# Two-branch multi-head attention layer with output projection and LayerNorm

A Trainium2 kernel in raw Bass, and a series of changes to it. Each change is traced through the code, then its result is given.

The kernel projects `x` through seven column groups of `w_in`, using sums of high and low f32r parts, and then runs two attention branches of 32 units each (4 row blocks by 8 heads). For a unit u, PE computes `scores(u)`, DVE masks, ACT applies `exp_unit(u)`, PE transposes `T_LAG` steps later, ACT copies the result to `probsT`, and PE multiplies by the values `PV_LAG` steps later. Transposes of probabilities and of gated outputs share two PSUM banks in the order of the list `slots`. The gated outputs are then multiplied by `w_out`, the residual is added, and LayerNorm gives `out`. Each engine has its own instruction stream, SBUF tensors sit at fixed and partly overlapping offsets, and semaphore counts alone order the engines.

## The inputs

The reference program's inputs, by name, type and shape:

~~~text
x: float32 [1, 512, 1024]
positions: int32 [1, 512]
w_in: float32 [1, 1024, 3272]
q_norm_g: float32 [1, 256]
w_uq: float32 [1, 256, 768]
kv_norm_g: float32 [1, 128]
w_ukv: float32 [1, 128, 1024]
w_out: float32 [1, 1024, 1024]
ln_g: float32 [1, 1024]
ln_b: float32 [1, 1024]
~~~

## The kernel

This version passes the check below. Parts that the changes do not touch are left out, as marked.

~~~python
import numpy as np
import concourse.bass as bass
from concourse import mybir
from contextlib import ExitStack
P = 128
SEQ, D_MODEL = 512, 1024
TT = SEQ // P
KT = D_MODEL // P
A_HEADS, A_DIM = 8, 64
A_WIDTH = A_HEADS * A_DIM
IDX_HEADS, IDX_DIM = 8, 32
TOP_K = min(256, SEQ // 4)
B_HEADS, NOPE, ROPE_D, V_DIM = 8, 64, 32, 64
B_QK = NOPE + ROPE_D
Q_LORA, KV_LORA = 256, 128
QL_T = Q_LORA // P
ALPHA = 2 ** 0.25
LN_EPS, RMS_EPS = 1e-5, 1e-6
BANK = 512
FREQ_A, FREQ_B = A_DIM // 2, ROPE_D // 2
NFREQ = FREQ_A + FREQ_B
NEG = -3.0e38
TAKEN = -3.3e38
def build(nc, x, xT, positions, freqs, w_in, q_norm_g, w_uq, kv_norm_g, w_ukv, w_out, ln_g, ln_b, out):
    f32, f32r, i32 = mybir.dt.float32, mybir.dt.float32r, mybir.dt.int32
    ACT, ALU = mybir.ActivationFunctionType, mybir.AluOpType
    c0 = 4 * A_WIDTH
    N_IDX = IDX_HEADS * IDX_DIM + IDX_DIM + IDX_HEADS
    N_LAT = Q_LORA + KV_LORA + ROPE_D
    GROUPS = [(c0, N_IDX), (c0 + N_IDX, N_LAT), (0, BANK), (A_WIDTH, BANK), (2 * A_WIDTH, BANK),
              (3 * A_WIDTH, BANK), (c0 + N_IDX + N_LAT, BANK)]
    G_IDX, G_LAT, G_Q, G_K, G_V, G_GA, G_GB = range(7)
    NG = len(GROUPS)
# ... lines 34 to 36 left out
    w_out_v = w_out.rearrange("(k p) (s c) -> p k s c", p=P, s=2)
    LOADS = [(w_in_v[:, 2 * q:2 * q + 2, c:c + n], n) for c, n in GROUPS for q in range(KT // 2)]
    C_UQN = 2 * len(LOADS)
    LOADS.append((w_uq_v[:, :, 0:B_HEADS * NOPE], B_HEADS * NOPE))
    C_UQP = 2 * len(LOADS)
    LOADS.append((w_uq_v[:, :, B_HEADS * NOPE:B_HEADS * B_QK], B_HEADS * ROPE_D))
    C_UKN = 2 * len(LOADS)
    C_UKV = C_UKN + 1
    LOADS.append((w_ukv_v, BANK))
    C_OUT = 2 * len(LOADS)
    LOADS += [(w_out_v[:, k], BANK) for k in range(KT)]
    NCHUNK = 2 * len(LOADS)
    RING = 8
    RPAIR = RING // 2
    def width(c):
        return LOADS[c // 2][1]
    ORDER = [3, 2, 1, 0]
    HEADS = A_HEADS
    NU_A = TT * HEADS
    NU = 2 * NU_A
    NPASS = 2 * TT
    def unit(u):
        v, h = divmod(u, HEADS)
        m = ORDER[v % TT]
        return v, m, h, (m + 1) * P
    O_AFTER = [NU_A + HEADS * (i + 1) + OT_AT - T_LAG for i in range(TT - 1)] + [NU]
    slots = []
    for u in range(NU + 1):
        if u < NU:
            slots.append(u)
        for i in range(TT):
            for b in range(2):
                if u == O_AFTER[i] + b * (i < TT - 1):
                    slots.append((i, b))
    OUT_AT = [NU_A + HEADS * (i + 1) + OT_AT + 2 for i in range(TT)]
    PIECES = [[slice(0, BANK), slice(BANK, D_MODEL)]] * (TT - 1) + [[slice(0, BANK), slice(BANK, BANK + BANK // 2),
                                                                    slice(BANK + BANK // 2, D_MODEL)]]
    slot_of = {x: n for n, x in enumerate(slots)}
    base = -(-nc.sbuf_base // 64) * 64
    def sb(name, kib, shape, dt=f32):
        return nc.alloc_sbuf_tensor_at(name, shape, dt, offset=base + int(kib * 1024))
    x_hi = sb("x_hi", 0, [P, KT, SEQ], f32r)
    x_lo = sb("x_lo", 16, [P, KT, SEQ], f32r)
    qbT = sb("qbT", 0, [B_QK, B_HEADS, SEQ])
    kaT_swap = sb("kaT_swap", 178, [P, A_HEADS, SEQ], f32r)
    wo_lo_a = sb("wo_lo_a", 178, [P, KT // 2, 2, BANK], f32r)
    w_hi = sb("w_hi", 32, [P, RING, BANK], f32r)
    w_lo = sb("w_lo", 48, [P, RING, BANK], f32r)
    wo_hi = sb("wo_hi", 32, [P, KT, 2, BANK], f32r)
    w_raw = sb("w_raw", 64, [P, RING, BANK])
    qpe_tok = sb("qpe_tok", 76, [P, TT, B_HEADS * ROPE_D])
    x_res = sb("x_res", 64, [P, 2, D_MODEL])
    lng = sb("lng", 72, [P, D_MODEL])
    lnb = sb("lnb", 76, [P, D_MODEL])
    iqT = sb("iqT", 80, [P, IDX_HEADS, SEQ - P], f32r)
    ikT = sb("ikT", 92, [P, SEQ], f32r)
    latT_hi = sb("latT_hi", 80, [P, QL_T + 1, SEQ], f32r)
    latT_lo = sb("latT_lo", 86, [P, QL_T + 1, SEQ], f32r)
    oT0 = sb("oT0", 80, [P, 2, KT, P], f32r)
    o_norm = sb("o_norm", 92, [P, A_WIDTH])
    tmp = sb("tmp", 94, [P, 2, BANK])
    y = sb("y", 94, [P, D_MODEL])
    y_last = sb("y_last", 0, [P, D_MODEL])
    x_raw = sb("x_raw", 98, [P, KT, SEQ])
    iq_st = sb("iq_st", 98, [P, TT - 1, IDX_HEADS, 4, IDX_DIM])
    ik_st = sb("ik_st", 110, [P, TT, 4, IDX_DIM])
    kaT = sb("kaT", 98, [P, A_HEADS, SEQ], f32r)
    wo_lo_b = sb("wo_lo_b", 98, [P, KT // 2, 2, BANK], f32r)
    q_tok = sb("q_tok", 114, [P, TT, A_WIDTH])
    k_tok = sb("k_tok", 122, [P, TT, A_WIDTH])
    kbT = sb("kbT", 114, [B_QK, B_HEADS, SEQ])
    relu = sb("relu", 130, [P, 4, BANK])
    q_tmp = sb("q_tmp", 130, [P, 2, BANK])
    vb = sb("vb", 130, [P, TT, B_HEADS * V_DIM])
    idx_tok = sb("idx_tok", 138, [P, TT, N_IDX])
    lat_tok = sb("lat_tok", 143, [P, TT, N_LAT])
    gate = sb("gate", 138, [P, TT, D_MODEL])
    warm = sb("warm", 154, [P, P])
    va = sb("va", 154, [P, TT, A_WIDTH])
    qaT = sb("qaT", 162, [P, A_HEADS, SEQ], f32r)
    oT1 = sb("oT1", 162, [P, 2, KT, P], f32r)
    probs = sb("probs", 16, [P, NPROBS, BANK])
# ... lines 119 to 128 left out
    def wo_lo(k, half):
        return (wo_lo_a if k < KT // 2 else wo_lo_b)[:, k % (KT // 2), half]
    def y_of(i):
        return y_last if i == TT - 1 else y
    SCORE_AT = {1: 0, 2: 2 * P, 3: 5 * P}
    at = 0
    def col(n):
        nonlocal at
        at += n
        return small[:, at - n:at]
# ... lines 139 to 141 left out
    top8 = col(8 * (TT - 1))
    neg_max, row_sum, rinv = col(8), col(NU), col(HEADS)
    stats, aggr, rstd = col(24), col(3), col(1)
    minus_half, unused = col(2 * TT), col(1)
    with ExitStack() as ctx:
        ps = ctx.enter_context(nc.psum_tensor("ps", [P, 8, BANK], f32))
        acc, side = ps[:, 0:4], ps[:, 4:8]
        ps_o, ps_y, ps_s, ps_pT = ps[:, 0:2], ps[:, 2:4], ps[:, 4:6], ps[:, 6:8]
        def sem(name):
            return ctx.enter_context(nc.semaphore(name))
# ... lines 152 to 154 left out
        xres_loaded = [sem(f"xres_loaded{i}") for i in range(2)]
        kaT_swapped, kpe_copied, stored = sem("kaT_swapped"), sem("kpe_copied"), sem("stored")
        const_ready = sem("const_ready")
        x_hi_ready, x_lo_ready = sem("x_hi_ready"), sem("x_lo_ready")
        w_hi_ready, w_lo_ready = sem("w_hi_ready"), sem("w_lo_ready")
# ... lines 160 to 165 left out
        acc_read = [sem(f"acc_read{i}") for i in range(4)]
        side_read = [sem(f"side_read{i}") for i in range(4)]
        trig_arg_ready, trig_ready = sem("trig_arg_ready"), sem("trig_ready")
        idx_split = sem("idx_split")
# ... lines 170 to 186 left out
        F_IQ, F_IK = 0, 2 * (TT - 1)
        F_LOGIT = F_IK + 1
        F_LAT = F_LOGIT + (TT - 1) * IDX_HEADS
        F_QT = F_LAT + QL_T + 1
        F_KT = F_QT + A_HEADS // 2
        F_END = F_KT + A_HEADS // 2
        A_QPE = NG * TT
        A_QN = A_QPE + TT
        A_KN = A_QN + 4
        A_VB = A_KN + 4
        A_END = A_VB + TT
        A_QPET, A_KPET = A_END + 2, A_END + 6
        def seen(n):
            return 2 * (n // 4)
        def last_seen(fills, bank):
            return seen([n for n in fills if n % 4 == bank][-1]) + 2
        ACC_LAST = [last_seen([*range(A_END), A_QPET, A_QPET + 1, A_KPET], b) for b in range(4)]
        SIDE_LAST = [last_seen(range(F_END), b) for b in range(4)]
        def wait_chunk_used(eng, c):
            g, k = divmod(c, KT)
            if k < KT - 1:
                eng.wait_ge(chunk_used, (KT - 1) * g + k + 1)
            else:
                eng.wait_ge(acc_ready, TT * (g + 1))
        def wait_tok(eng, g, m):
            eng.wait_ge(acc_read[m], 2 * (g + 1))
        def out_ps(i, b):
            bank = (ps_s[:, 0], ps_s[:, 1], ps_o[:, 0])[b] if i == TT - 1 else ps_y[:, b]
            return bank[:, 0:PIECES[i][b].stop - PIECES[i][b].start]
        def wait_wo_hi(eng, j):
            if j < RING:
                eng.wait_ge(wo_hi_ready, j + 1)
            else:
                eng.wait_ge(w_hi_ready, C_OUT + j - RING + 1)
        @block.sync
        def _(sp):
            def load(q):
                if q >= RPAIR and 2 * q < C_OUT + RING:
                    sp.wait_ge(w_lo_ready, 2 * (q - RPAIR) + 2)
                elif q >= RPAIR:
                    sp.wait_ge(w_lo_ready, C_OUT + q - RPAIR - C_OUT // 2 + 1)
                    sp.wait_ge(wo_lo_ready, q - RPAIR - C_OUT // 2 + 1)
                src, n = LOADS[q]
                s = 2 * (q % RPAIR)
                sp.dma_start(w_raw[:, s:s + 2, 0:n], src).then_inc(w_loaded[q % RPAIR], 16)
            xT_v = xT.rearrange("(k p) t -> p k t", p=P)
            for q, (a, b) in enumerate(((0, 1), (1, 2), (2, 4), (4, 6), (6, 8))):
                sp.dma_start(x_raw[:, a:b, :], xT_v[:, a:b, :]).then_inc(x_loaded[q], 16)
                if q >= 2:
                    load(q - 1)
                if q == 2:
                    sp.dma_start(pos_i[:, :], positions).then_inc(pos_loaded, 16)
                    sp.dma_start(freq_sb[:, :], freqs).then_inc(pos_loaded, 16)
            sp.dma_start(gq, q_norm_g).then_inc(norm_g_loaded, 16)
            sp.dma_start(gkv, kv_norm_g).then_inc(norm_g_loaded, 16)
            for q in range(RPAIR, C_OUT // 2):
                load(q)
            for b in range(4):
                sp.wait_ge(side_read[b], SIDE_LAST[b])
            for a in range(2):
                sp.dma_start(kaT_swap[A_DIM * a:A_DIM * (a + 1)].bitcast(f32), kaT[A_DIM * (1 - a):A_DIM * (2 - a)].bitcast(f32)).then_inc(kaT_swapped, 16)
            sp.wait_ge(acc_ready, A_END + 2)
            for q in range(C_OUT // 2, C_OUT // 2 + RPAIR):
                load(q)
            sp.wait_ge(acc_read[2], ACC_LAST[2])
            sp.dma_start(kbT[NOPE:B_QK, 1:B_HEADS, :],
                         kbT[NOPE:B_QK, 0:1, :].broadcast_to([ROPE_D, B_HEADS - 1, SEQ])).then_inc(kpe_copied, 16)
            for q in range(C_OUT // 2 + RPAIR, len(LOADS)):
                load(q)
            sp.wait_ge(w_lo_ready, C_OUT + KT)
            sp.wait_ge(wo_lo_ready, KT)
            sp.dma_start(lng[:, :], ln_g.broadcast_to([P, D_MODEL])).then_inc(ln_loaded, 16)
            sp.dma_start(lnb[:, :], ln_b.broadcast_to([P, D_MODEL])).then_inc(ln_loaded, 16)
            for i in range(2):
                m = ORDER[i]
                sp.dma_start(x_res[:, i, :], x[m * P:(m + 1) * P, :]).then_inc(xres_loaded[i], 16)
            for i, m in enumerate(ORDER):
                for b, cols in enumerate(PIECES[i]):
                    sp.wait_ge(y_ready, 2 * i + b + 1)
                    sp.dma_start(out[m * P:(m + 1) * P, cols], y_of(i)[:, cols]).then_inc(stored, 16)
                if i + 2 < TT:
                    m2 = ORDER[i + 2]
                    sp.dma_start(x_res[:, i, :], x[m2 * P:(m2 + 1) * P, :]).then_inc(xres_loaded[i], 16)
            sp.wait_ge(stored, 16 * sum(len(pieces) for pieces in PIECES))
        @block.gpsimd
        def _(pool):
            pool.memset(warm[:, :], 0.0).then_inc(warm_ready, 1)
            pool.memset(causal[:, :], 0.0).then_inc(const_ready, 1)
            pool.memset(ident[:, :], 0.0).then_inc(const_ready, 1)
            pool.memset(minus_half, -0.5).then_inc(const_ready, 1)
            pool.wait_ge(const_ready, 3)
            pool.affine_select(out=causal[:, :], in_=causal[:, :], compare_op=ALU.is_ge, fill=NEG,
                               base=SEQ - P, pattern=[[-1, SEQ]], channel_multiplier=1).then_inc(const_ready, 1)
            pool.affine_select(out=ident[:, :], in_=ident[:, :], compare_op=ALU.not_equal, fill=1.0,
                               base=0, pattern=[[-1, P]], channel_multiplier=1).then_inc(const_ready, 1)
            def rotate_queries(m):
                wait_tok(pool, G_Q, m)
# ... lines 284 to 286 left out
                src, t1, t2 = (v.rearrange("p (h a f) -> p h a f", a=2, f=FREQ_A)
                               for v in (q_tok[:, m, :], q_tmp[:, 0, :], q_tmp[:, 1, :]))
                cos, sin = (trig[:, j, m, 0:FREQ_A].unsqueeze(1).broadcast_to([P, A_HEADS, FREQ_A]) for j in (1, 0))
                if m > 0:
                    pool.wait_ge(q_rotated, 2 * m)
# ... lines 292 to 297 left out
            for c in range(C_OUT):
# ... lines 299 to 302 left out
                if c == KT * (G_Q + 1) - 1:
                    pool.wait_ge(const_ready, 5)
                    pool.wait_ge(lat_ms_ready, 1)
                    pool.tensor_tensor(lat_r, lat_r, minus_half, ALU.pow).then_inc(lat_rs_ready, 1)
                if c in Q_ROTATE_AT:
                    rotate_queries(Q_ROTATE_AT.index(c))
            for m in range(TT):
# ... lines 310 to 312 left out
                else:
                    pool.wait_ge(qpe_rotated, 2 * m)
                n = B_HEADS * ROPE_D
                src, t1, t2 = (v.rearrange("p (h a f) -> p h a f", a=2, f=FREQ_B)
                               for v in (qpe_tok[:, m, :], tmp[:, 0, 0:n], tmp[:, 1, 0:n]))
                cos, sin = (trig[:, j, m, FREQ_A:NFREQ].unsqueeze(1).broadcast_to([P, B_HEADS, FREQ_B]) for j in (1, 0))
                for a in range(2):
                    pool.tensor_tensor(t1[:, :, a], src[:, :, a], cos, ALU.mult).then_inc(q_step, 1)
# ... lines 321 to 324 left out
            for k in range(KT):
# ... lines 326 to 328 left out
                if k == 0:
                    pool.wait_ge(scores_ready, NU_A)
                pool.tensor_tensor(wo_lo(k, 0), w_raw[:, c % RING, :], wo_hi[:, k, 0], ALU.subtract).then_inc(w_lo_ready, 1)
            for i in range(TT):
                pool.wait_ge(var_ready, i + 1)
                pool.tensor_tensor(rstd, aggr[:, 2:3], minus_half[:, 0:1], ALU.pow).then_inc(rstd_ready, 1)
        @block.scalar
        def _(act):
            act.dma_start(w_raw[:, 0:2, 0:N_IDX], LOADS[0][0]).then_inc(w_loaded[0], 16)
            def split_hi(c):
                n, s = width(c), c % RING
                act.wait_ge(w_loaded[(c // 2) % RPAIR], 16 * (c // 2 // RPAIR + 1))
                if c >= C_OUT:
                    k, half = divmod(c - C_OUT, 2)
                    dst = wo_hi[:, k, half]
                else:
                    dst = w_hi[:, s, 0:n]
                    if c >= RING:
                        wait_chunk_used(act, c - RING)
                act.activation(dst, w_raw[:, s, 0:n], ACT.Copy).then_inc(w_hi_ready, 1)
# ... lines 349 to 364 left out
            def evac_idxT(n):
                act.wait_ge(side_ready, n + 1)
                if n < F_IK:
                    m, quad = divmod(n, 2)
                    dst = iqT[:, 4 * quad:4 * quad + 4, m * P:(m + 1) * P]
                else:
                    dst = ikT[:, :].rearrange("p (a b) -> p a b", a=4)
                act.activation(dst, side[:, n % 4].rearrange("p (a b) -> p a b", a=4), ACT.Copy).then_inc(side_read[n % 4], 2)
            def relu_unit(i):
                n, N = F_LOGIT + i, (2 + i // IDX_HEADS) * P
                act.wait_ge(side_ready, n + 1)
                if i >= 4:
                    act.wait_ge(relu_used, i - 3)
                act.activation(relu[:, i % 4, 0:N], side[:, n % 4, 0:N], ACT.Relu, scale=IDX_DIM ** -0.5).then_inc(side_read[n % 4], 2)
            def evac_lat_hi():
                act.wait_ge(norm_g_loaded, 32)
                for t in range(QL_T + 1):
                    n = F_LAT + t
                    act.wait_ge(side_ready, n + 1)
                    act.activation(latT_hi[:, t, :], side[:, n % 4], ACT.Copy,
                                   scale=gq[:, t:t + 1] if t < QL_T else gkv).then_inc(lat_hi_ready, 1)
            def high_parts(first, i):
                dst, n = (qaT if first == F_QT else kaT), first + i
                act.wait_ge(side_ready, n + 1)
                for a in range(2):
                    rows = slice(A_DIM * a, A_DIM * (a + 1))
                    act.activation(dst[rows, 2 * i + a, :], side[rows, n % 4], ACT.Copy).then_inc(a_hi_ready, 1)
            for g in range(NG):
                nxt = KT * (g + 1)
                for j in range(KT - 1):
# ... lines 395 to 407 left out
                        else:
                            for i in range(4 * (j - 2), 4 * (j - 1)):
                                relu_unit(i)
                    if g == G_GA and j >= QT_AT:
                        high_parts(F_QT, j - QT_AT)
                    if g == G_GB and j >= KT_AT:
                        high_parts(F_KT, j - KT_AT)
                evac_group(g)
                if g == G_Q:
                    for i in range(4 * (KT - 3), 4 * (KT - 2)):
                        relu_unit(i)
                if g == G_V:
                    evac_lat_hi()
                if g == G_GA:
                    for i in range(KT - 1 - QT_AT, A_HEADS // 2):
                        high_parts(F_QT, i)
                if g == G_GB:
                    for i in range(KT - 1 - KT_AT, A_HEADS // 2):
                        high_parts(F_KT, i)
                for c in range(nxt + KT - (2 if g == G_IDX else 1), min(nxt + KT, C_OUT)):
                    split_hi(c)
            act.wait_ge(const_ready, 5)
            act.activation(unused, minus_half[:, 0:1], ACT.Exp)
            for m in range(TT):
                act.wait_ge(acc_ready, A_QPE + m + 1)
                act.activation(qpe_tok[:, m, :], acc[:, m, 0:B_HEADS * ROPE_D], ACT.Copy).then_inc(acc_read[m], 2)
            def evac_qpeT(j):
                quad, r = divmod(j, 2)
                act.wait_ge(acc_ready, A_END + quad + 1)
                ins = act.activation(qbT[NOPE:B_QK, 4 * quad + r, :], ps_y[32 * r:32 * r + 32, quad], ACT.Copy)
                if r == 1:
                    ins.then_inc(acc_read[2 + quad], 1)
            def exp_unit(u):
                N = unit(u)[3]
                act.wait_ge(masked_ready, u + 1)
                act.activation(probs[:, u % NPROBS, 0:N], probs[:, u % NPROBS, 0:N], ACT.Exp, bias=neg_max[:, u % 8:u % 8 + 1],
                               scale=-1.0, accum_out=row_sum[:, u:u + 1]).then_inc(probs_ready, 1)
            for first, dst in ((A_QN, qbT), (A_KN, kbT)):
                for p in range(4):
                    act.wait_ge(acc_ready, first + p + 1)
                    act.activation(dst[0:NOPE, 2 * p, :], acc[0:NOPE, p], ACT.Copy).then_inc(acc_read[p], 1)
                if first == A_QN:
                    for u in range(2):
                        exp_unit(u)
            for m in range(TT):
                act.wait_ge(acc_ready, A_VB + m + 1)
                act.activation(vb[:, m, :], acc[:, m], ACT.Copy).then_inc(acc_read[m], 2)
            def copy_probsT(u):
                N = unit(u)[3]
                act.wait_ge(transposed, slot_of[u] + 1)
                if u >= 3:
                    act.wait_ge(pv_done, u - 2)
                act.activation(probsT[:, u % 3, 0:N], ps_pT[:, slot_of[u] % 2, 0:N], ACT.Copy).then_inc(probsT_copied, 1)
            def copy_oT_hi(i, b):
                n = slot_of[i, b]
                if i >= 2 and b == 0:
                    act.wait_ge(out_ps_ready, 2 * (i - 1))
                act.wait_ge(transposed, n + 1)
                act.activation((oT0, oT1)[i % 2][:, 0, 4 * b:4 * b + 4, :],
                               ps_pT[:, n % 2].rearrange("p (a b) -> p a b", a=4), ACT.Copy).then_inc(oT_hi_ready, 1)
            for u in range(NU + T_LAG):
                if u >= T_LAG:
                    copy_probsT(u - T_LAG)
                i, j = divmod(u - NU_A, HEADS)
                if 0 < i < TT and OT_AT <= j < OT_AT + 2:
                    copy_oT_hi(i - 1, j - OT_AT)
                if 2 <= u < NU:
                    exp_unit(u)
                if 0 <= u - PET_AT - 1 < 4:
                    evac_qpeT(u - PET_AT - 1)
                if u == PET_AT + 7:
                    act.wait_ge(acc_ready, A_END + 3)
                    act.activation(kbT[NOPE:B_QK, 0, :], ps_y[0:ROPE_D, 0], ACT.Copy).then_inc(acc_read[2], 2)
                if 0 <= u - WO_LATE < RING:
                    split_hi(C_OUT + RING + u - WO_LATE)
            for b in range(2):
                copy_oT_hi(TT - 1, b)
        @block.vector
        def _(dve):
            count = [0]
            def step(ins):
                ins.then_inc(dve_step, 1)
                count[0] += 1
                return count[0]
            def after(ins):
                dve.wait_ge(dve_step, step(ins))
            V = nc.vector
            def x_low(k):
                dve.wait_ge(x_loaded[k if k < 2 else 1 + k // 2], 16)
                dve.wait_ge(x_hi_ready, k + 1)
                V.tensor_tensor(x_lo[:, k, :], x_raw[:, k, :], x_hi[:, k, :], ALU.subtract).then_inc(x_lo_ready, 1)
# ... lines 499 to 502 left out
            ROUND = 1.5 * 2 ** 23
# ... lines 504 to 583 left out
            for m in range(TT):
                rope(kpe_tok[:, m, :], lat_tok[:, m, Q_LORA + KV_LORA:N_LAT], m, 1, FREQ_B, FREQ_A)
                dve.sem_inc(kpe_rotated, 1)
            dve.wait_ge(const_ready, 5)
            for i in range((TT - 1) * IDX_HEADS):
                m, h = 1 + i // IDX_HEADS, i % IDX_HEADS
                N = (m + 1) * P
                sc = score[:, SCORE_AT[m]:SCORE_AT[m] + N]
                n = F_LOGIT + i
                dve.wait_ge(side_read[n % 4], seen(n) + 2)
                if h > 0:
                    dve.wait_ge(relu_used, i)
# ... lines 596 to 610 left out
            for t in range(QL_T + 1):
                n = F_LAT + t
                dve.wait_ge(lat_hi_ready, t + 1)
                V.scalar_tensor_tensor(out=latT_lo[:, t, :], in0=side[:, n % 4], scalar=gq[:, t:t + 1] if t < QL_T else gkv,
                                       in1=latT_hi[:, t, :], op0=ALU.mult, op1=ALU.subtract).then_inc(side_read[n % 4], 2)
            for m in range(TT):
                wait_tok(dve, G_K, m)
                rope(k_tok[:, m, :], k_tok[:, m, :], m, A_HEADS, FREQ_A, 0)
                dve.sem_inc(k_rotated, 1)
            for first, dst in ((F_QT, qaT), (F_KT, kaT)):
                for h in range(A_HEADS):
# ... lines 622 to 625 left out
                    if a == 1:
                        ins.then_inc(side_read[n % 4], 2)
            def evac_qpeT(j):
                quad, r = divmod(j, 2)
                dve.wait_ge(acc_ready, A_END + quad + 1)
                ins = V.tensor_copy(qbT[NOPE:B_QK, 4 * quad + 2 + r, :], ps_y[64 + 32 * r:96 + 32 * r, quad])
                if r == 1:
                    ins.then_inc(acc_read[2 + quad], 1)
# ... lines 634 to 653 left out
            def normalise(v):
                dve.wait_ge(pv_done, HEADS * (v + 1))
                after(V.reciprocal(rinv, row_sum[:, HEADS * v:HEADS * (v + 1)]))
                V.tensor_tensor(o_norm[:, :].rearrange("p (h d) -> p h d", h=HEADS),
                                ps_o[:, v % 2].rearrange("p (h d) -> p h d", h=HEADS),
                                rinv.unsqueeze(2).broadcast_to([P, HEADS, A_DIM]), ALU.mult).then_inc(o_ps_read, 1)
            def apply_gate(v):
                m = ORDER[v % TT]
                cols = slice(A_WIDTH * (v // TT), A_WIDTH * (v // TT + 1))
                dve.wait_ge(o_ps_read, v + 1)
                wait_tok(dve, G_GB if v >= TT else G_GA, m)
                V.tensor_tensor(gate[:, m, cols], o_norm[:, :], gate[:, m, cols], ALU.mult).then_inc(o_ready, 1)
            def copy_oT_lo(i, b):
                dst = (oT0, oT1)[i % 2]
                dve.wait_ge(oT_hi_ready, 2 * i + b + 1)
                V.tensor_tensor(dst[:, 1, 4 * b:4 * b + 4, :], ps_pT[:, slot_of[i, b] % 2].rearrange("p (a b) -> p a b", a=4),
                                dst[:, 0, 4 * b:4 * b + 4, :], ALU.subtract).then_inc(oT_lo_ready, 1)
            def wo_high(j):
                c = C_OUT + j
                dve.wait_ge(w_loaded[(c // 2) % RPAIR], 16 * (c // 2 // RPAIR + 1))
                if j == 0:
                    dve.wait_ge(acc_ready, A_END)
                V.tensor_copy(wo_hi[:, j // 2, j % 2], w_raw[:, c % RING, :]).then_inc(wo_hi_ready, 1)
            def wo_low(k):
                c = C_OUT + 2 * k + 1
                dve.wait_ge(w_loaded[(c // 2) % RPAIR], 16 * (c // 2 // RPAIR + 1))
                wait_wo_hi(dve, c - C_OUT)
                if k == 0:
                    dve.wait_ge(scores_ready, NU_A)
                V.tensor_tensor(wo_lo(k, 1), w_raw[:, c % RING, :], wo_hi[:, k, 1], ALU.subtract).then_inc(wo_lo_ready, 1)
            def ln_residual(i, b):
# ... lines 685 to 697 left out
            def ln_stats(i):
                dve.wait_ge(dve_step, count[0])
                after(V.bn_aggr(aggr[:, 0:2], stats[:, 0:12 if i < TT - 1 else 24]))
                V.tensor_scalar(aggr[:, 2:3], aggr[:, 1:2], LN_EPS, None, ALU.add).then_inc(var_ready, 1)
            def ln_centre(i, b):
                cols, v = PIECES[i][b], y_of(i)
                if i == 0 and b == 0:
                    dve.wait_ge(ln_loaded, 32)
                step(V.scalar_tensor_tensor(out=v[:, cols], in0=v[:, cols], scalar=aggr[:, 0:1], in1=lng[:, cols],
                                            op0=ALU.subtract, op1=ALU.mult))
            def ln_scale(i, b):
                cols, v = PIECES[i][b], y_of(i)
                dve.wait_ge(dve_step, count[0])
                dve.wait_ge(rstd_ready, i + 1)
                V.scalar_tensor_tensor(out=v[:, cols], in0=v[:, cols], scalar=rstd, in1=lnb[:, cols],
                                       op0=ALU.mult, op1=ALU.add).then_inc(y_ready, 1)
            def ln_schedule(t):
                u = OUT_AT[t]
                return [(u + 5, lambda: ln_residual(t, 0)), (u + 8, lambda: ln_residual(t, 1)), (u + 9, lambda: ln_stats(t)),
                        (u + 9, lambda: ln_centre(t, 0)), (u + 10, lambda: ln_centre(t, 1)),
                        (u + 10, lambda: ln_scale(t, 0)), (u + 11, lambda: ln_scale(t, 1))]
            for u in range(NU):
# ... lines 720 to 733 left out
                if 0 <= u - WO_LATE - 3 < RING and (u - WO_LATE - 3) % 2 == 0:
                    wo_low(4 + (u - WO_LATE - 3) // 2)
                if 0 < i and OT_AT <= j < OT_AT + 2:
                    copy_oT_lo(i - 1, j - OT_AT)
# ... lines 738 to 741 left out
            for at_u, take in ln_schedule(TT - 3):
                if at_u >= NU:
                    take()
            normalise(NPASS - 1)
# ... lines 746 to 748 left out
            for t in range(TT - 2, TT):
                pieces = range(len(PIECES[t]))
                for b in pieces:
                    ln_residual(t, b)
# ... lines 753 to 758 left out
        def _(pe):
            mm = nc.tensor.matmul
            def products(dst, pairs, start, stop):
                for j, (a, b) in enumerate(pairs):
                    ins = mm(dst, a, b, start=start and j == 0, stop=stop and j == len(pairs) - 1)
                return ins
            def group(g, beside=None):
# ... lines 766 to 797 left out
            def fill(n):
                if n >= 4:
                    pe.wait_ge(side_read[n % 4], seen(n))
                return side[:, n % 4]
            def idx_transposes(n):
                if n == 0:
                    pe.wait_ge(idx_split, TT)
                    pe.wait_ge(const_ready, 5)
                bank = fill(n)
                for j in range(4):
# ... lines 808 to 814 left out
            def idx_logits(i):
                m, h = 1 + i // IDX_HEADS, i % IDX_HEADS
                N = (m + 1) * P
                bank = fill(F_LOGIT + i)
                if i == 0:
                    for n in range(F_IK - 3, F_IK + 1):
                        pe.wait_ge(side_read[n % 4], seen(n) + 2)
                mm(bank[:, 0:N], iqT[:, h, (m - 1) * P:m * P], ikT[:, 0:N], start=True, stop=True).then_inc(side_ready, 1)
            def lat_transposes():
                pe.wait_ge(lat_normed, 2 * TT)
                for t in range(QL_T + 1):
                    bank = fill(F_LAT + t)
                    for m in range(TT):
                        ins = nc.tensor.transpose(bank[:, m * P:(m + 1) * P], lat_tok[:, m, t * P:(t + 1) * P], ident[:, :])
                    ins.then_inc(side_ready, 1)
# ... lines 830 to 839 left out
            def beside(g, k):
# ... lines 841 to 851 left out
                if g == G_GB and k >= KT_AT:
                    a_transposes(F_KT, k - KT_AT)
            pe.wait_ge(warm_ready, 1)
            for _ in range(NWARM):
# ... lines 856 to 858 left out
            def wait_chunk(c):
                pe.wait_ge(w_hi_ready, c + 1)
                pe.wait_ge(w_lo_ready, c + 1)
            for n in range(F_LAT, F_LAT + QL_T + 1):
                pe.wait_ge(side_read[n % 4], seen(n) + 2)
            npe = B_HEADS * ROPE_D
            wait_chunk(C_UQP + 1)
            for m in range(TT):
                pe.wait_ge(acc_read[m], seen(A_QPE + m))
                t0 = slice(m * P, (m + 1) * P)
                for t in range(QL_T):
# ... lines 870 to 873 left out
            for p in range(4):
                pe.wait_ge(acc_read[p], seen(A_QN + p))
                for t in range(QL_T):
                    s, cols = (C_UQN + t) % RING, slice(p * P, (p + 1) * P)
                    ins = products(acc[:, p], ((w_hi[:, s, cols], latT_hi[:, t, :]), (w_hi[:, s, cols], latT_lo[:, t, :]),
                                               (w_lo[:, s, cols], latT_hi[:, t, :])), t == 0, t == QL_T - 1)
                ins.then_inc(acc_ready, 1)
            def scores(u):
                v, m, h, N = unit(u)
                b = u % 2
                if u < 2:
                    pe.wait_ge(side_read[b], SIDE_LAST[b])
                else:
                    pe.wait_ge(masked_ready, u - 1)
                t = slice(m * P, (m + 1) * P)
                if v < TT:
                    if u == 0:
                        for n in range(F_QT, F_END):
                            pe.wait_ge(side_read[n % 4], seen(n) + 2)
                    mm(ps_s[:, b, 0:N], qaT[:, h, t], kaT[:, h, 0:N], start=True, stop=False)
                    if u == 0:
                        pe.wait_ge(kaT_swapped, 32)
                    ins = mm(ps_s[:, b, 0:N], qaT[:, h, t], kaT_swap[:, h, 0:N], start=False, stop=True)
                else:
                    if u == NU_A:
                        for p in range(4):
                            pe.wait_ge(acc_read[p], ACC_LAST[p])
                        pe.wait_ge(kpe_copied, 16)
                    ins = mm(ps_s[:, b, 0:N], qbT[:, h, t], kbT[:, h, 0:N], start=True, stop=True)
                ins.then_inc(scores_ready, 1)
            for u in range(2):
                scores(u)
            wait_chunk(C_UKV)
            for p in range(4):
                pe.wait_ge(acc_read[p], seen(A_KN + p))
                s, cols = C_UKN % RING, slice(p * P, (p + 1) * P)
                products(acc[:, p], ((w_hi[:, s, cols], latT_hi[:, QL_T, :]), (w_hi[:, s, cols], latT_lo[:, QL_T, :]),
                                     (w_lo[:, s, cols], latT_hi[:, QL_T, :])), True, True).then_inc(acc_ready, 1)
            def qpe_transposes():
                pe.wait_ge(qpe_rotated, 2 * TT)
                for quad in range(2):
                    pe.wait_ge(acc_read[2 + quad], seen(A_QPET + quad))
                    for m in range(TT):
                        ins = nc.tensor.transpose(ps_y[:, quad, m * P:(m + 1) * P], qpe_tok[:, m, quad * P:(quad + 1) * P], ident[:, :])
                    ins.then_inc(acc_ready, 1)
            def kpe_transposes():
                pe.wait_ge(kpe_rotated, TT)
                pe.wait_ge(acc_read[2], seen(A_KPET))
                for m in range(TT):
                    ins = nc.tensor.transpose(ps_y[0:ROPE_D, 0, m * P:(m + 1) * P], kpe_tok[:, m, :], ident[:, :])
                ins.then_inc(acc_ready, 1)
            for m in range(TT):
                pe.wait_ge(acc_read[m], seen(A_VB + m))
                s, t0 = C_UKV % RING, slice(m * P, (m + 1) * P)
                products(acc[:, m], ((latT_hi[:, QL_T, t0], w_hi[:, s, :]), (latT_hi[:, QL_T, t0], w_lo[:, s, :]),
                                     (latT_lo[:, QL_T, t0], w_hi[:, s, :])), True, True).then_inc(acc_ready, 1)
            def slot(n):
                if n < 2:
                    pe.wait_ge(side_read[2 + n], SIDE_LAST[2 + n])
                elif isinstance(slots[n - 2], int):
                    pe.wait_ge(probsT_copied, slots[n - 2] + 1)
                else:
                    i, b = slots[n - 2]
                    pe.wait_ge(oT_lo_ready, 2 * i + b + 1)
                return ps_pT[:, n % 2]
            def transposes(u):
                v, m, h, N = unit(u)
                bank = slot(slot_of[u])
                pe.wait_ge(probs_ready, u + 1)
                for j in range(m + 1):
                    ins = nc.tensor.transpose(bank[:, j * P:(j + 1) * P], probs[:, u % NPROBS, j * P:(j + 1) * P], ident[:, :])
                ins.then_inc(transposed, 1)
            def outputs(u):
# ... lines 947 to 957 left out
                for j in range(m + 1):
                    ins = mm(ps_o[:, v % 2, h * A_DIM:(h + 1) * A_DIM], probsT[:, u % 3, j * P:(j + 1) * P],
                             vals[:, j, h * A_DIM:(h + 1) * A_DIM], start=(j == 0), stop=(j == m))
                ins.then_inc(pv_done, 1)
            def o_transposes(i, b):
                m = ORDER[i]
                bank = slot(slot_of[i, b])
                pe.wait_ge(o_ready, TT + i + 1)
                for j in range(4):
                    ins = nc.tensor.transpose(bank[:, j * P:(j + 1) * P], gate[:, m, (4 * b + j) * P:(4 * b + j + 1) * P], ident[:, :])
                ins.then_inc(transposed, 1)
            def out_products(i, a, z):
                last = i == TT - 1
                for n in range(a, z):
                    b, r = divmod(n, 3 * KT)
                    k, j = divmod(r, 3)
                    cols = PIECES[i][b]
                    half, wcols = cols.start // BANK, slice(cols.start % BANK, cols.start % BANK + cols.stop - cols.start)
                    if b == 0 and j == 0 and k in (0, KT // 2):
                        pe.wait_ge(oT_hi_ready, 2 * i + 1 + (k > 0))
                        pe.wait_ge(oT_lo_ready, 2 * i + 1 + (k > 0))
                    if n == 0:
                        if i == 0:
                            pe.wait_ge(w_lo_ready, C_OUT + KT)
                            pe.wait_ge(wo_lo_ready, KT)
                    if r == 0:
                        if last:
                            if b < 2:
                                pe.wait_ge(masked_ready, NU)
                            else:
                                pe.wait_ge(o_ps_read, NPASS - 1)
                        elif i == 0:
                            pe.wait_ge(acc_read[2 + b], ACC_LAST[2 + b])
                        else:
                            pe.wait_ge(out_ps_read, 2 * i - 1 + b)
                    o, w = ((0, wo_hi[:, k, half]), (0, wo_lo(k, half)), (1, wo_hi[:, k, half]))[j]
                    ins = mm(out_ps(i, b), oT[i % 2][:, o, k, :], w[:, wcols], start=(r == 0), stop=(r == 3 * KT - 1))
                    if r == 3 * KT - 1:
                        ins.then_inc(out_ps_ready, 1)
            oT = (oT0, oT1)
            NSTEP = 6 * KT
            per = NSTEP // HEADS
            for u in range(NU + PV_LAG):
                if 2 <= u < NU:
                    scores(u)
                if 0 <= u - T_LAG < NU:
                    transposes(u - T_LAG)
                if u - PV_LAG >= 0:
                    outputs(u - PV_LAG)
                if u == PET_AT:
                    qpe_transposes()
                if u == PET_AT + 6:
                    kpe_transposes()
                i, j = divmod(u - NU_A, HEADS)
                if 0 < i < TT and OT_AT <= j < OT_AT + 2:
                    o_transposes(i - 1, j - OT_AT)
                for t in range(TT - 1):
                    if 0 <= u - OUT_AT[t] < HEADS:
                        out_products(t, per * (u - OUT_AT[t]), per * (u - OUT_AT[t] + 1))
            done = per * (NU + PV_LAG - OUT_AT[TT - 2])
            out_products(TT - 2, done, NSTEP - LAST_STEPS)
            for b in range(2):
                o_transposes(TT - 1, b)
            out_products(TT - 2, NSTEP - LAST_STEPS, NSTEP)
            out_products(TT - 1, 0, 3 * KT * len(PIECES[TT - 1]))
LAST_STEPS = 6
NWARM = 9
T_LAG, PV_LAG = 3, 4
NPROBS = 5
OT_AT = 5
QT_AT, KT_AT = 4, 4
PET_AT = 8
WO_EARLY, WO_LATE = 14, 36
Q_ROTATE_AT = [28, 33, 38, 43]
def kernel(**inputs):
    import concourse.bacc as bacc
    from concourse.bass_utils import run_bass_kernel_spmd
    nc = bacc.Bacc("TRN2", target_bir_lowering=False, num_devices=1)
    a = {n: np.asarray(v) for n, v in inputs.items()}
    uq = a["w_uq"][0].reshape(Q_LORA, B_HEADS, B_QK)
    ukv = a["w_ukv"][0].reshape(KV_LORA, B_HEADS, NOPE + V_DIM)
    def parts(w, n):
        return np.concatenate([w[:, :, :n].reshape(w.shape[0], -1), w[:, :, n:].reshape(w.shape[0], -1)], axis=1)
    freqs = np.concatenate([np.float32(10000.0) ** (-np.arange(0, d, 2, dtype=np.float32) / np.float32(d))
                            for d in (A_DIM, ROPE_D)]).astype(np.float32)
    arrays = {
        "x": a["x"][0],
        "xT": a["x"][0].T,
        "positions": a["positions"][0].reshape(TT, P).T,
        "freqs": np.tile(freqs, (P, 1)),
        "w_in": a["w_in"][0],
        "q_norm_g": a["q_norm_g"][0].reshape(QL_T, P).T,
        "w_uq": parts(uq, NOPE),
        "kv_norm_g": a["kv_norm_g"][0].reshape(1, P).T,
        "w_ukv": parts(ukv, NOPE),
        "w_out": a["w_out"][0],
        "ln_g": a["ln_g"],
        "ln_b": a["ln_b"],
    }
    arrays = {n: np.ascontiguousarray(v) for n, v in arrays.items()}
    aps = {n: nc.dram_tensor(f"in_{n}", v.shape, mybir.dt.from_np(v.dtype), kind="ExternalInput").ap()
           for n, v in arrays.items()}
    out = nc.dram_tensor("out_y", (SEQ, D_MODEL), mybir.dt.float32, kind="ExternalOutput").ap()
    build(nc, out=out, **aps)
    r = run_bass_kernel_spmd(nc, [{f"in_{n}": v for n, v in arrays.items()}], core_ids=[0])
    return r.results[0]["out_y"].reshape(1, SEQ, D_MODEL)
~~~

## The check

Each version is built for the chip and then run in the instruction-level simulator with its race detector on. The run must end, and the outputs must be finite and agree with the reference within bounds. A version can fail by a data race (a PSUM bank conflict among them), a semaphore race, a deadlock, NaN or inf, wrong values, a read of memory that it has not written, or a refusal by the build. The simulator fills memory that was never written with NaN and refuses most reads of bytes that still belong to an earlier tile.

## Change 1, to the kernel above

~~~diff
--- before.py
+++ after.py
@@ -426,8 +426,6 @@
                         high_parts(F_KT, i)
                 for c in range(nxt + KT - (2 if g == G_IDX else 1), min(nxt + KT, C_OUT)):
                     split_hi(c)
-            act.wait_ge(const_ready, 5)
-            act.activation(unused, minus_half[:, 0:1], ACT.Exp)
             for m in range(TT):
                 act.wait_ge(acc_ready, A_QPE + m + 1)
                 act.activation(qpe_tok[:, m, :], acc[:, m, 0:B_HEADS * ROPE_D], ACT.Copy).then_inc(acc_read[m], 2)
~~~

The change removes the early Exp into unused on the scalar engine, together with the wait on const_ready in front of it. Two things are to be checked: whether every later scalar-engine access is ordered after its producers without that const_ready wait, and whether exp_unit gets its activation table and all its operands without the removed Exp.

`const_ready` reaches 5 through the pool engine's memsets of `causal`, `ident` and `minus_half` and its two `affine_select` calls. In SBUF, ACT's code after the removed lines touches `qpe_tok`, `qbT`, `kbT`, `probs`, `vb`, `probsT`, `oT0`, `oT1`, `w_raw`, `wo_hi` and columns of `neg_max` and `row_sum`. Each access has its own wait: `acc_ready`, `masked_ready`, `transposed`, or `w_loaded` in `split_hi`. None names the three constants. PE, DVE and pool each wait for `const_ready` 5 in their own streams. A wait lowers no count and the Exp carried no `then_inc`, so every other threshold is unchanged and no ordering that a later access needs is lost.

`exp_unit(u)` reads `probs[:, u % NPROBS, 0:N]` and `neg_max` after `masked_ready` u + 1, and writes one `row_sum` column per unit. `unused` is none of its operands. As for the table, the Trainium skill's page "ScalarE: Activation LUTs" states that the compiler back end puts a load before every activation that needs one. The load then falls no later than `exp_unit(0)`, which may cost time and changes no value.

Verdict: it passes the check.

Result: the version passed the check.

## Change 2, to the kernel above

~~~diff
--- before.py
+++ after.py
@@ -241,10 +241,12 @@
             sp.dma_start(gkv, kv_norm_g).then_inc(norm_g_loaded, 16)
             for q in range(RPAIR, C_OUT // 2):
                 load(q)
-            for b in range(4):
-                sp.wait_ge(side_read[b], SIDE_LAST[b])
-            for a in range(2):
-                sp.dma_start(kaT_swap[A_DIM * a:A_DIM * (a + 1)].bitcast(f32), kaT[A_DIM * (1 - a):A_DIM * (2 - a)].bitcast(f32)).then_inc(kaT_swapped, 16)
+            for n in range(F_KT, F_END):
+                sp.wait_ge(side_read[n % 4], seen(n) + 2)
+                h = 2 * (n - F_KT)
+                for a in range(2):
+                    sp.dma_start(kaT_swap[A_DIM * a:A_DIM * (a + 1), h:h + 2, :].bitcast(f32),
+                                 kaT[A_DIM * (1 - a):A_DIM * (2 - a), h:h + 2, :].bitcast(f32)).then_inc(kaT_swapped, 16)
             sp.wait_ge(acc_ready, A_END + 2)
             for q in range(C_OUT // 2, C_OUT // 2 + RPAIR):
                 load(q)
@@ -426,11 +428,11 @@
                         high_parts(F_KT, i)
                 for c in range(nxt + KT - (2 if g == G_IDX else 1), min(nxt + KT, C_OUT)):
                     split_hi(c)
-            act.wait_ge(const_ready, 5)
-            act.activation(unused, minus_half[:, 0:1], ACT.Exp)
             for m in range(TT):
                 act.wait_ge(acc_ready, A_QPE + m + 1)
                 act.activation(qpe_tok[:, m, :], acc[:, m, 0:B_HEADS * ROPE_D], ACT.Copy).then_inc(acc_read[m], 2)
+            act.wait_ge(const_ready, 5)
+            act.activation(unused, minus_half[:, 0:1], ACT.Exp)
             def evac_qpeT(j):
                 quad, r = divmod(j, 2)
                 act.wait_ge(acc_ready, A_END + quad + 1)
@@ -892,7 +894,7 @@
                             pe.wait_ge(side_read[n % 4], seen(n) + 2)
                     mm(ps_s[:, b, 0:N], qaT[:, h, t], kaT[:, h, 0:N], start=True, stop=False)
                     if u == 0:
-                        pe.wait_ge(kaT_swapped, 32)
+                        pe.wait_ge(kaT_swapped, 16 * A_HEADS)
                     ins = mm(ps_s[:, b, 0:N], qaT[:, h, t], kaT_swap[:, h, 0:N], start=False, stop=True)
                 else:
                     if u == NU_A:
~~~

The change copies kaT into kaT_swap by head pairs, each after its own fill, raises the kaT_swapped wait to 16 * A_HEADS, and moves the early Exp after the qpe_tok copies. Two things are to be checked: whether that count equals the sum of all the transfers' increments, and whether each side_read wait covers both ACT's and DVE's writes of the kaT heads being copied.

The loop covers fills `F_KT` = 38 to 41, with two values of `a` each: eight transfers, each adding 16 to `kaT_swapped`. The sum is 128, and `16 * A_HEADS` is also 128, so the wait passes only when every transfer has landed in full. It stands before PE's first read of `kaT_swap`, and all later heads follow it in PE's stream.

`high_parts(F_KT, i)` writes heads 2i and 2i + 1 from fill 38 + i, and SP's `h = 2 * (n - F_KT)` picks the same pair. SP's counts are 20, 20, 22 and 22 on banks 2, 3, 0 and 1, the values of `SIDE_LAST`. DVE adds the 2 for a fill at its odd head (`if a == 1`), while ACT signals only `a_hi_ready`. In the passing kernel `fill(n)` itself waits for `side_read` alone before a bank is overwritten, although ACT also reads the q fills there. DVE waits for ACT's `a_hi_ready` before each low part, so DVE's increment already stands for ACT's part, and the same loop serves `kaT`. Each pair is complete before its copy.

The moved Exp remains the single write of `unused` in ACT's stream, behind its own `const_ready` wait.

Verdict: it passes the check.

Result: the version passed the check.

## Change 3, on top of change 2

~~~diff
--- before.py
+++ after.py
@@ -428,6 +428,8 @@
                         high_parts(F_KT, i)
                 for c in range(nxt + KT - (2 if g == G_IDX else 1), min(nxt + KT, C_OUT)):
                     split_hi(c)
+            act.wait_ge(const_ready, 5)
+            act.activation(unused, minus_half[:, 0:1], ACT.Exp)
             for m in range(TT):
                 act.wait_ge(acc_ready, A_QPE + m + 1)
                 act.activation(qpe_tok[:, m, :], acc[:, m, 0:B_HEADS * ROPE_D], ACT.Copy).then_inc(acc_read[m], 2)
~~~

The change puts a const_ready wait and an Exp into unused back in front of the qpe_tok copies, while the pair after them stays. Two things are to be checked: whether the two scalar-engine writes of unused are ordered well enough for the race detector, and whether the qpe_tok copies and their acc_read increments still come when PE and the pool engine need them.

The version it starts from has one Exp into `unused`, after the `qpe_tok` copies; a second now stands before them. Neither carries a `then_inc`. Between the two, ACT waits for `acc_ready` 29, 30, 31 and 32 and for `const_ready` 5. PE's products behind `acc_ready` wait for `acc_read[m]` at 14, the group fills of each bank, and for chunk counts up to `C_UQP + 2` = 60, whose `split_hi` calls lie above the first Exp. `const_ready` is pool work. No semaphore value that ACT observes between the two writes can show that the first has completed.

The copies of `qpe_tok` keep their waits. The Exp in front of them needs only five pool increments made at the start, so ACT reaches the copies, and each adds 2 to `acc_read[m]`. That lifts 14 to 16, which PE's A_QN products demand through `seen(A_QN + p)`. Nothing is held up there.

The second Exp after the copies therefore writes `unused` without synchronisation against the first, a data race. Both store the Exp of one unchanged `minus_half` column, so a chip would end with the same value.

Verdict: it fails with a data race.

Result: the version failed with a data race.

~~~text
RaceCondition: Single-core race (core 0)
WRITE(small_97) without proper synchronization with prior op WRITE(small_97) which is Activation instruction #151, but this WRITE is only synchronized with Activation instructions through #148.
Prior Instruction I-911 : ACT Activation wait:S[const_ready]>=5 out=[dt.float32@small_97_set+195:[[256, 128], [1, 1]]] in=[dt.float32@small_97_set+187:[[256, 128], [1, 1]], 0, 1, 0] func=ActivationFunctionType.Exp 
Current Instruction I-921 : ACT Activation wait:S[const_ready]>=5 out=[dt.float32@small_97_set+195:[[256, 128], [1, 1]]] in=[dt.float32@small_97_set+187:[[256, 128], [1, 1]], 0, 1, 0] func=ActivationFunctionType.Exp 
~~~
